# A change to a kernel

A Trainium2 kernel in Tile for eight cores. Each change is traced through the code before it is run; then its result is given, and at the end why.

## The inputs

From the reference program:

~~~python
D_MODEL = 2048
BATCH = 1
SEQ = 256
DEPTH = 1
N_META = 16
HEAD_DIM = 64
MIX_WIDTH = D_MODEL
RWKV_WIDTH = MIX_WIDTH // 2
SB_WIDTH = MIX_WIDTH - RWKV_WIDTH
RWKV_HEADS = RWKV_WIDTH // HEAD_DIM
SB_HEADS = SB_WIDTH // HEAD_DIM
DECAY_LORA = 64
ICLR_LORA = 64
GATE_LORA = 160
RWKV_COLS = 3 * RWKV_WIDTH + DECAY_LORA + ICLR_LORA + GATE_LORA
SB_COLS = 3 * SB_WIDTH
IN_COLS = RWKV_COLS + SB_COLS
D_FF = ((8 * D_MODEL // 3 + 255) // 256) * 256
CONV_WIDTH = 3
SB_BLOCK = 128
DEEPNORM_ALPHA = (2.0 * DEPTH) ** 0.25
DEEPNORM_BETA = (8.0 * DEPTH) ** -0.25
LN_EPS = 1e-5
GN_EPS = 64e-5
RMS_EPS = 1e-6
kernel_name = "hymba_rwkv7_stickbreak_deepnorm_convffn"
_first_inputs = setup_float32
_narrow_inputs = setup_float32
~~~

## The kernel

This version passes the check below.

~~~python
import math
import ml_dtypes
import numpy as np
import concourse.bass as bass
import concourse.tile as tile
from concourse import mybir
AF = mybir.ActivationFunctionType
OP = mybir.AluOpType
BF = mybir.dt.bfloat16
F32 = mybir.dt.float32
GR = [list(range(8))]
T = 272
T0 = 14
N1 = T - T0
ALPHA = 2.0 ** 0.25
LAM = math.exp(-0.5)
CH = [(0, 96), (96, 192), (192, 272)]
D_FF = 5632
FF = 704
def input_shard_spec():
    A = ("core_a", "core_b", "hbm")
    return {
        "rwkv_w0": (None, A), "rwkv_a0": (None, A), "rwkv_k_k": (None, A), "rwkv_k_a": (None, A),
        "rwkv_gn_g": (None, A), "rwkv_gn_b": (None, A), "sb_norm_g": (None, A),
        "rwkv_w2": (None, None, A), "rwkv_a2": (None, None, A), "rwkv_g2": (None, None, A),
        "rwkv_r_k": (None, A, None), "w_out": (None, None, A),
        "ffn_conv_w": (None, None, A), "ffn_conv_b": (None, A), "ffn_w_down": (None, A, None),
    }
class _Consts:
    def __init__(self):
        self.cols, self.off, self.n = [], {}, 0
    def add(self, name, a):
        b = np.zeros((128, a.shape[1]), np.float32)
        b[: a.shape[0]] = a
        self.off[name] = (self.n, a.shape[1])
        self.cols.append(b)
        self.n += a.shape[1]
    def table(self):
        return np.concatenate(self.cols, axis=1)
def _consts():
    i = np.arange(128)
    c = _Consts()
    blk = (i[:, None] // 64 == i[None, :] // 64).astype(np.float32)
    c.add("blk", blk)
    c.add("cen", np.eye(128) - blk / 64)
    c.add("blk64", blk / 64)
    c.add("ntri", -(i[:, None] >= i[None, :]).astype(np.float32))
    c.add("nones", -np.ones((128, 128)))
    s = np.arange(96)
    su = (s[:, None] < s[None, :]).astype(np.float32)
    iu = (s[:, None] <= s[None, :]).astype(np.float32)
    c.add("m4", np.concatenate([-su, iu, su, iu], axis=1))
    off = lambda m: ((s[:, None] // (2 * m) == s[None, :] // (2 * m)) & (s[:, None] // m % 2 == 1) & (s[None, :] // m % 2 == 0)).astype(np.float32)
    c.add("nm1", -off(1))
    c.add("m1t", off(1).T)
    for m in (2, 4, 8, 16, 32, 64):
        c.add("lv%d" % m, off(m) + np.eye(96))
    sel = np.zeros((128, 64))
    for p in range(128):
        for t in range(2):
            sel[p, t * 32 + 2 * (p % 16) + t] = 1
    c.add("sel", sel)
    f = _Consts()
    f.add("avg8", (i[:, None] // 8 == i[None, :] // 8) / 8.0)
    f.add("avg4", (i[:, None] % 32 == i[None, :] % 32) / 4.0)
    f.add("ones", np.ones((128, 128)))
    return c, f
def kernel(tc, ins, outs):
    _kernel(tc, ins, outs)
def _kernel(tc, ins, outs, dbg=None):
    nc = tc.nc
    V, S, G, P = nc.vector, nc.scalar, nc.gpsimd, nc.tensor
    out = outs[0]
    cb, cf = _consts()
    tab = nc.inline_tensor(cb.table().astype(ml_dtypes.bfloat16), name="ctab")
    tabf = nc.inline_tensor(cf.table().astype(np.float32), name="ftab")
    with tc.sbuf_pool(name="sb", bufs=1) as pool, tc.psum_pool(name="ps", bufs=1) as pp:
        def sb(name, shape, dt=BF, tag=None, bufs=None):
            if tag is None:
                return pool.tile(shape, dt, name=name)
            return pool.tile(shape, dt, name=name, tag=tag, bufs=bufs)
        def ps(shape=(128, 512), dt=F32, tag="ps", bufs=4):
            return pp.tile(list(shape), dt, name=tag, tag=tag, bufs=bufs)
        def dump(name, ap):
            if dbg is not None and name in dbg:
                nc.sync.dma_start(out=dbg[name][:], in_=ap)
        pid = nc.sync.partition_id()
        pidv = nc.vector.partition_id()
        pidg = nc.gpsimd.partition_id()
        X01 = sb("X01", [128, 2, 2048], tag="xf", bufs=1)
        x0, x1 = X01[:, 0, :], X01[:, 1, :]
        nc.sync.dma_start(out=x0, in_=ins["x"][0, 0:128, :])
        nc.sync.dma_start(out=x1, in_=ins["x"][0, 128:256, :])
        xm = sb("xm", [128, 256])
        nc.scalar.dma_start(out=xm[:], in_=ins["meta_tokens"][:, :].rearrange("t (c f) -> (t c) f", f=256))
        CF = sb("cf", [128, cf.n], F32)
        nc.scalar.dma_start(out=CF[:], in_=tabf[:, :])
        S.preload_act_table_set("natural_log_exp_and_others")
        w_in = ins["w_in"][0]
        wl = sb("wl", [128, 16, 288], tag="wl", bufs=1)
        nc.sync.dma_start(out=wl[:], in_=w_in[:, 3072:3360].rearrange("(k p) n -> p k n", p=128))
        W = {}
        Wall = sb("Wall", [128, 6, 16, 128], tag="big", bufs=1)
        CB = sb("cb", [128, cb.n])
        def loadw(n, o):
            W[n] = Wall[:, len(W)]
            nc.sync.dma_start(out=W[n], in_=w_in[:, bass.ds(pid * 128 + o, 128)].rearrange("(k p) n -> p k n", p=128))
        loadw("k", 1024)
        nc.sync.dma_start(out=CB[:], in_=tab[:, :])
        loadw("r", 0)
        loadw("v", 2048)
        loadw("sq", 3360)
        loadw("sk", 4384)
        loadw("sv", 5408)
        C = lambda n: CB[:, cb.off[n][0]: cb.off[n][0] + cb.off[n][1]]
        Cf = lambda n: CF[:, cf.off[n][0]: cf.off[n][0] + cf.off[n][1]]
        rA, rB, rC = sb("rA", [32, 128]), sb("rB", [32, 128]), sb("rC", [64, 128])
        idt = sb("idt", [128, 128])
        ident = idt[:]
        G.memset(ident, 1.0)
        G.affine_select(ident, ident, [[1, 128]], OP.is_equal, 0.0, base=0, channel_multiplier=-1)
        V.memset(rB[:], 0.0)
        V.memset(rC[:], 0.0)
        eps = sb("eps", [128, 4], F32)
        V.memset(eps[:, 0:1], 1e-5)
        V.memset(eps[:, 1:2], 64e-5)
        V.memset(eps[:, 2:3], 1e-6)
        V.memset(eps[:, 3:4], 8 * math.log(2.0))
        G.dma_start(out=rA[0:16, :], in_=ins["emb_ln_g"][:].rearrange("(k p) -> k p", p=128))
        G.dma_start(out=rA[16:32, :], in_=ins["emb_ln_b"][:].rearrange("(k p) -> k p", p=128))
        mu = ins["rwkv_mu"]
        G.dma_start(out=rB[0:3, :], in_=mu[0, 0:3072].rearrange("(k c) -> k c", c=1024)[:, bass.ds(pidg * 128, 128)])
        G.dma_start(out=rB[3:5, :], in_=mu[0, 3072:3328].rearrange("(k p) -> k p", p=128))
        w2a2 = sb("w2a2", [128, 128])
        G.dma_start(out=w2a2[0:64, :], in_=ins["rwkv_w2"][0])
        G.dma_start(out=w2a2[64:128, :], in_=ins["rwkv_a2"][0])
        for r, n in ((6, "rwkv_w0"), (7, "rwkv_a0"), (8, "rwkv_k_k"), (9, "rwkv_k_a")):
            G.dma_start(out=rB[r:r + 1, :], in_=ins[n][0:1, :])
        G.dma_start(out=rB[5:6, 0:32], in_=mu[0:1, 3328:3360])
        G.dma_start(out=rB[10:11, :], in_=ins["rwkv_r_k"][0:1, :, :].rearrange("a h d -> a (h d)"))
        for r, n in ((11, "rwkv_gn_g"), (12, "rwkv_gn_b"), (13, "sb_norm_g")):
            G.dma_start(out=rB[r:r + 1, :], in_=ins[n][0:1, :])
        g2 = sb("g2", [128, 2, 128])
        G.dma_start(out=g2[:, 0, :], in_=ins["rwkv_g2"][0, 0:128, :])
        G.dma_start(out=g2[0:32, 1, :], in_=ins["rwkv_g2"][0, 128:160, :])
        G.dma_start(out=rC[0:16, :], in_=ins["ln1_g"][0, :].rearrange("(k p) -> k p", p=128))
        G.dma_start(out=rC[16:32, :], in_=ins["ln1_b"][0, :].rearrange("(k p) -> k p", p=128))
        for i in range(3):
            G.dma_start(out=rC[32 + 6 * i: 37 + 6 * i, :], in_=ins["ffn_conv_w"][0, i, 0:640].rearrange("(k p) -> k p", p=128))
            G.dma_start(out=rC[37 + 6 * i: 38 + 6 * i, 0:64], in_=ins["ffn_conv_w"][0, i:i + 1, 640:704])
        G.dma_start(out=rC[50:55, :], in_=ins["ffn_conv_b"][0, 0:640].rearrange("(k p) -> k p", p=128))
        G.dma_start(out=rC[55:56, 0:64], in_=ins["ffn_conv_b"][0:1, 640:704])
        G.dma_start(out=rC[56:58, :], in_=ins["ln1_g"][0, bass.ds(pidg * 256, 256)].rearrange("(k p) -> k p", p=128))
        wo = sb("wo", [128, 16, 256])
        nc.sync.dma_start(out=wo[:], in_=ins["w_out"][0].rearrange("(k p) n -> p k n", p=128))
        wu = sb("wu", [128, 16, 1408])
        w_up = ins["ffn_w_up"][0]
        nc.sync.dma_start(out=wu[:, :, 0:704], in_=w_up[:, bass.ds(pid * FF, FF)].rearrange("(k p) n -> p k n", p=128))
        nc.sync.dma_start(out=wu[:, :, 768:1408], in_=w_up[:, bass.ds(pid * FF + D_FF, 640)].rearrange("(k p) n -> p k n", p=128))
        nc.sync.dma_start(out=wu[:, :, 704:768], in_=w_up[:, bass.ds(pid * FF + D_FF + 640, 64)].rearrange("(k p) n -> p k n", p=128))
        st = sb("st", [128, 9, 6], F32)
        mv = sb("mv", [128, 3, 2], F32)
        rstd = sb("rstd", [128, 3], F32)
        nmr = sb("nmr", [128, 3], F32)
        def rs_nm(i):
            S.activation(rstd[:, i:i + 1], mv[:, i, 1:2], AF.Ln, bias=eps[:, 0:1])
            S.activation(rstd[:, i:i + 1], rstd[:, i:i + 1], AF.Exp, scale=-0.5)
        def nrm(i, ap):
            V.scalar_tensor_tensor(nmr[:, i:i + 1], mv[:, i, 0:1], -1.0, rstd[:, i:i + 1], OP.mult, OP.mult)
            V.tensor_scalar(ap, ap, rstd[:, i:i + 1], nmr[:, i:i + 1], OP.mult, OP.add)
        V.bn_stats(st[:, 8, :], xm[:])
        V.bn_aggr(mv[:, 2, :], st[:, 8:9, :])
        me = sb("me", [128, 2], F32)
        V.tensor_copy(me[:, 0:1], mv[:, 2, 0:1])
        V.scalar_tensor_tensor(me[:, 1:2], mv[:, 2, 0:1], mv[:, 2, 0:1], mv[:, 2, 1:2], OP.mult, OP.add)
        mp = ps(tag="pz", bufs=2)
        P.matmul(mp[:, 0:2], lhsT=Cf("avg8"), rhs=me[:], start=True, stop=True)
        for c in range(4):
            V.bn_stats(st[:, c, :], x0[:, 512 * c:512 * c + 512])
        V.bn_aggr(mv[:, 0, :], st[:, 0:4, :])
        rs_nm(0)
        mm2 = sb("mm2", [128, 1], F32)
        V.tensor_copy(mv[:, 2, 0:1], mp[:, 0:1])
        V.tensor_tensor(mm2[:], mv[:, 2, 0:1], mv[:, 2, 0:1], OP.mult)
        V.tensor_tensor(mv[:, 2, 1:2], mp[:, 1:2], mm2[:], OP.subtract)
        rs_nm(2)
        for c in range(2):
            V.bn_stats(st[:, 4 + c, :], x1[:, 512 * c:512 * c + 512])
        nrm(0, x0)
        for c in range(2, 4):
            V.bn_stats(st[:, 4 + c, :], x1[:, 512 * c:512 * c + 512])
        V.bn_aggr(mv[:, 1, :], st[:, 4:8, :])
        rs_nm(1)
        S.preload_act_table_set("sigmoid_and_others")
        nrm(2, xm[:])
        rp = ps([128, 1024], BF, "pz", 2)
        P.transpose(rp[:, 0:32], rA[:], ident[0:32, 0:32])
        colA = sb("colA", [128, 32], F32)
        V.tensor_copy(colA[:], rp[:, 0:32])
        hT = sb("hT", [128, 16, T], tag="hT", bufs=1)
        pm = ps([128, 1024], BF, "pz", 2)
        for h in range(2):
            P.transpose(pm[:, 128 * h:128 * h + 128], xm[:, 128 * h:128 * h + 128], ident)
        hm = sb("hm", [128, 2, 8, 16], F32)
        gv = colA[:, 0:16].rearrange("p (c h) -> p h c", h=2)
        bv = colA[:, 16:32].rearrange("p (c h) -> p h c", h=2)
        for h in range(2):
            V.tensor_tensor(hm[:, h], pm[:, 128 * h:128 * h + 128].rearrange("p (t c) -> p c t", c=8), gv[:, h, :].unsqueeze(2).broadcast_to([128, 8, 16]), OP.mult)
            G.tensor_tensor(hT[:, h::2, 0:16], hm[:, h], bv[:, h, :].unsqueeze(2).broadcast_to([128, 8, 16]), OP.add)
        nrm(1, x1)
        pts = []
        for k4 in range(4):
            pt = ps([128, 4, 256], BF, "ps", 4)
            for kk in range(4):
                P.transpose(pt[:, kk, 0:128], x0[:, 512 * k4 + 128 * kk:512 * k4 + 128 * kk + 128], ident)
            pts.append(pt)
        for k in range(16):
            pt, kk = pts[k // 4], k % 4
            P.transpose(pt[:, kk, 128:256], x1[:, 128 * k:128 * k + 128], ident)
            if k % 2 == 0:
                V.tensor_scalar(hT[:, k, 16:T], pt[:, kk, :], colA[:, k:k + 1], colA[:, 16 + k:17 + k], OP.mult, OP.add)
            else:
                S.activation(hT[:, k, 16:T], pt[:, kk, :], AF.Identity, bias=colA[:, 16 + k:17 + k], scale=colA[:, k:k + 1])
        dump("hT", hT[:])
        rp2 = ps([128, 1024], BF, "pz", 2)
        P.transpose(rp2[:, 0:32], rB[:], ident[0:32, 0:32])
        colB = sb("colB", [128, 32], F32)
        V.tensor_copy(colB[:], rp2[:, 0:32])
        col = lambda i: colB[:, i - 64:i - 63]
        omm = sb("omm", [128, 8], F32)
        V.tensor_scalar(omm[:, 0:6], colB[:, 0:6], -1.0, 1.0, OP.mult, OP.add)
        V.tensor_scalar(omm[:, 6:7], col(73), -1.0, 1.0, OP.mult, OP.add)
        def projg(a, w, lo, n):
            for k in range(16):
                P.matmul(a[0:n, 0:T], lhsT=w[:, k, lo:lo + n], rhs=hT[:, k, :], start=k == 0, stop=k == 15)
                if k % 4 == 3:
                    yield
        def proj(w, lo, n):
            a = ps()
            for _ in projg(a, w, lo, n):
                pass
            return a
        def mix(a, i, n, name):
            t = sb(name, [128, T], F32, {"l1": "q1", "l2": "q2", "l3": "q3"}.get(name), 1)
            m = colB[0:n, i:i + 1]
            S.activation(t[0:n, :], a[0:n, 0:T], AF.Identity, scale=omm[0:n, i:i + 1])
            V.scalar_tensor_tensor(t[0:n, 1:T], a[0:n, 0:T - 1], m, t[0:n, 1:T], OP.mult, OP.add)
            return t
        yrw = sb("yrw", [128, N1])
        ysb = sb("ysb", [128, N1])
        gg = sb("gg", [128, T])
        colC = sb("colC", [128, 64], F32)
        ST = [(0, 128), (128, 256), (256, 272)]
        def side():
            qT, kT = sb("qT", [128, T]), sb("kT", [128, T])
            a = ps(tag="pz", bufs=2)
            yield from projg(a, W["sq"], 0, 128)
            S.mul(qT[:], a[:, 0:T], 0.125)
            a = ps(tag="pz", bufs=2)
            yield from projg(a, W["sk"], 0, 128)
            S.copy(kT[:], a[:, 0:T])
            vt = sb("vt", [128, 3, 128])
            for i, (s0, s1) in enumerate(ST):
                a = ps(tag="pz", bufs=2)
                for k in range(16):
                    P.matmul(a[0:s1 - s0, 0:128], lhsT=hT[:, k, s0:s1], rhs=W["sv"][:, k, :], start=k == 0, stop=k == 15)
                    if k % 8 == 7:
                        yield
                S.copy(vt[0:s1 - s0, i, :], a[0:s1 - s0, 0:128])
            lg = sb("lg", [128, 2, T])
            for j, (lo, n) in enumerate(((128, 128), (256, 32))):
                a = ps(tag="pz", bufs=2)
                yield from projg(a, wl, lo, n)
                t = mix(a, 4 + j, n, "l%d" % (2 + j))
                G.tensor_scalar(t[0:n], t[0:n], -1.0, 80.0, OP.mult, OP.min)
                S.activation(t[0:n], t[0:n], AF.Exp)
                G.tensor_scalar(t[0:n], t[0:n], 1.0, None, OP.add)
                with nc.allow_low_precision(reason="bf16 matmul operand"):
                    V.reciprocal(lg[0:n, j, :], t[0:n])
                yield
            a = ps(tag="pz", bufs=2)
            P.matmul(a[:, 0:T], lhsT=g2[:, 0, :], rhs=lg[:, 0, :], start=True, stop=False)
            P.matmul(a[:, 0:T], lhsT=g2[0:32, 1, :], rhs=lg[0:32, 1, :], start=False, stop=True)
            S.copy(gg[:], a[:, 0:T])
            a = ps([128, 1024], BF, "pz", 2)
            P.transpose(a[:, 0:64], rC[:], ident[0:64, 0:64])
            S.copy(colC[:], a[:, 0:64])
            yield
            po = ps(tag="po", bufs=1)
            for h in range(2):
                d = slice(64 * h, 64 * h + 64)
                SP = []
                for i, (s0, s1) in enumerate(ST):
                    m, n = s1 - s0, T - s0
                    z = ps(tag="pz", bufs=2)
                    P.matmul(z[0:m, 0:n], lhsT=kT[d, s0:s1], rhs=qT[d, s0:T], start=True, stop=True)
                    e = sb("e%d%d" % (h, i), [128, T], F32, "e", 2)
                    S.activation(e[0:m, 0:n], z[0:m, 0:n], AF.Abs)
                    S.activation(e[0:m, 0:n], e[0:m, 0:n], AF.Exp, scale=-1.0)
                    S.activation(e[0:m, 0:n], e[0:m, 0:n], AF.Ln, bias=1.0)
                    sp = sb("sp%d%d" % (h, i), [128, T])
                    V.scalar_tensor_tensor(sp[0:m, 0:n], z[0:m, 0:n], 0.0, e[0:m, 0:n], OP.max, OP.add)
                    G.affine_select(sp[0:m, 0:m], sp[0:m, 0:m], [[1, m]], OP.is_gt, 0.0, base=0, channel_multiplier=-1)
                    SP.append(sp)
                    yield
                AT = []
                for i, (s0, s1) in enumerate(ST):
                    m, n = s1 - s0, T - s0
                    z = ps(tag="pz", bufs=2)
                    P.matmul(z[0:m, 0:n], lhsT=kT[d, s0:s1], rhs=qT[d, s0:T], start=True, stop=False)
                    P.matmul(z[0:m, 0:n], lhsT=C("ntri")[0:m, 0:m], rhs=SP[i][0:m, 0:n], start=False, stop=i == 2)
                    for j in range(i + 1, 3):
                        j0, j1 = ST[j]
                        P.matmul(z[0:m, j0 - s0:n], lhsT=C("nones")[0:j1 - j0, 0:m], rhs=SP[j][0:j1 - j0, 0:T - j0], start=False, stop=j == 2)
                    at = sb("at%d%d" % (h, i), [128, T], BF, "at", 3)
                    S.activation(at[0:m, 0:n], z[0:m, 0:n], AF.Exp)
                    G.affine_select(at[0:m, 0:m], at[0:m, 0:m], [[1, m]], OP.is_gt, 0.0, base=0, channel_multiplier=-1)
                    AT.append(at)
                    yield
                for i, (s0, s1) in enumerate(ST):
                    m, n = s1 - s0, T - s0
                    P.matmul(po[d, s0:T], lhsT=vt[0:m, i, d], rhs=AT[i][0:m, 0:n], start=i == 0, stop=i == 2)
                yield
            osq = sb("osq", [128, T])
            S.activation(osq[:], po[:, 0:T], AF.Square)
            yield
            pv = ps(tag="pz", bufs=2)
            P.matmul(pv[:, 0:T], lhsT=C("blk64"), rhs=osq[:], start=True, stop=True)
            ors = sb("ors", [128, T], F32)
            S.activation(ors[:], pv[:, 0:T], AF.Ln, bias=eps[:, 2:3])
            S.activation(ors[:], ors[:], AF.Exp, scale=-0.5)
            V.scalar_tensor_tensor(ysb[:], po[:, T0:T], col(77), ors[:, T0:T], OP.mult, OP.mult)
            dump("ysb", ysb[:])
        sg_ = side()
        def pump(n=1):
            for _ in range(n):
                next(sg_, None)
        l1 = mix(proj(wl, 0, 128), 3, 128, "l1")
        la = sb("la", [128, T])
        S.activation(la[0:64, :], l1[0:64, :], AF.Tanh)
        V.tensor_copy(la[64:128, :], l1[64:128, :])
        ak = proj(W["k"], 0, 128)
        px = ps()
        P.matmul(px[:, 0:T], lhsT=w2a2[0:64, :], rhs=la[0:64, :], start=True, stop=True)
        sg = sb("sg", [128, T], F32)
        S.activation(sg[:], px[:, 0:T], AF.Sigmoid, bias=col(70))
        pa = ps()
        P.matmul(pa[:, 0:T], lhsT=w2a2[64:128, :], rhs=la[64:128, :], start=True, stop=True)
        aa = sb("aa", [128, T], F32)
        S.activation(aa[:], pa[:, 0:T], AF.Sigmoid, bias=col(71))
        S.preload_act_table_set("natural_log_exp_and_others")
        km = mix(ak, 1, 128, "km")
        ksq = sb("ksq", [128, T])
        S.activation(ksq[:], km[:], AF.Square, scale=col(72))
        NC = 3
        cs = sb("cs", [128, 290], F32)
        V.memset(cs[:, 0:1], 0.0)
        V.memset(cs[:, T + 1:290], 0.0)
        V.tensor_tensor_scan(cs[:, 1:T + 1], sg[:], sg[:], 0.0, OP.add, OP.bypass)
        mid = sb("mid", [128, 4], F32)
        for c, (a, b) in enumerate(CH):
            V.tensor_copy(mid[:, c:c + 1], cs[:, (a + b) // 2:(a + b) // 2 + 1])
        csm = sb("csm", [128, 2, 288], F32)
        mb = mid[:, 0:3].unsqueeze(2).broadcast_to([128, 3, 96])
        V.tensor_tensor(csm[:, 1, :].rearrange("p (c t) -> p c t", c=3), cs[:, 1:289].rearrange("p (c t) -> p c t", c=3), mb, OP.subtract)
        V.tensor_tensor(csm[:, 0, :].rearrange("p (c t) -> p c t", c=3), cs[:, 0:288].rearrange("p (c t) -> p c t", c=3), mb, OP.subtract)
        ff = sb("ff", [128, 2], F32)
        V.tensor_tensor(ff[:], mid[:, 1:3], mid[:, 0:2], OP.subtract)
        Ew, Ei, Ep = sb("Ew", [128, T], F32, "q5", 1), sb("Ei", [128, T], F32, "q6", 1), sb("Ep", [128, T], F32, "q7", 1)
        S.activation(Ei[:], csm[:, 1, 0:T], AF.Exp, scale=LAM)
        S.activation(Ep[:], csm[:, 0, 0:T], AF.Exp, scale=-LAM)
        S.activation(Ew[:], csm[:, 1, 0:T], AF.Exp, scale=-LAM)
        S.activation(ff[:], ff[:], AF.Exp, scale=-LAM)
        ar = proj(W["r"], 0, 128)
        pk = ps()
        P.matmul(pk[:, 0:T], lhsT=C("blk"), rhs=ksq[:], start=True, stop=True)
        rn = sb("rn", [128, T], F32, "q1", 1)
        V.tensor_scalar(rn[:], pk[:, 0:T], 1e-24, 65536.0, OP.max, OP.mult)
        S.activation(rn[:], rn[:], AF.Ln)
        S.activation(rn[:], rn[:], AF.Exp, scale=-0.5, bias=eps[:, 3:4])
        t1 = sb("t1", [128, T], F32)
        G.tensor_scalar(t1[:], aa[:], col(73), omm[:, 6:7], OP.mult, OP.add)
        kp = sb("kp", [128, T], F32)
        G.tensor_tensor(kp[:], km[:], t1[:], OP.mult)
        rm = mix(ar, 0, 128, "rm")
        kkn = sb("kkn", [128, T], F32)
        KR = sb("KR", [128, 2, T])
        BK = sb("BK", [128, 2, T])
        V.scalar_tensor_tensor(kkn[:], km[:], col(72), rn[:], OP.mult, OP.mult)
        V.tensor_tensor(KR[:, 0, :], kkn[:], Ep[:], OP.mult)
        V.tensor_tensor(aa[:], aa[:], Ei[:], OP.mult)
        V.tensor_tensor(BK[:, 0, :], kkn[:], aa[:], OP.mult)
        V.tensor_tensor(KR[:, 1, :], rm[:], Ew[:], OP.mult)
        V.tensor_tensor(BK[:, 1, :], kp[:], Ei[:], OP.mult)
        av_ = proj(W["v"], 0, 128)
        vm32 = mix(av_, 2, 128, "vm32")
        vm = sb("vm", [128, T])
        G.tensor_copy(vm[:], vm32[:])
        rk = sb("rk", [128, T])
        G.tensor_tensor(rk[:], rm[:], kp[:], OP.mult)
        rkw = sb("rkw", [128, 128])
        G.tensor_scalar(rkw[:], C("blk"), col(74), None, OP.mult)
        m4 = C("m4")
        GA, X, NI, TK = [], [], [], []
        for c, (a, b) in enumerate(CH):
            n = b - a
            ga = sb("ga%d" % c, [96, 2, 4, 96])
            xx = sb("xx%d" % c, [96, 2, 2, 96])
            ni = sb("ni%d" % c, [96, 2, 96])
            for h in range(2):
                d = slice(64 * h, 64 * h + 64)
                pq = ps()
                P.matmul(pq[0:n, 0:2 * n], lhsT=BK[d, 0, a:b], rhs=KR[d, :, a:b], start=True, stop=True)
                P.matmul(pq[0:n, 2 * n:4 * n], lhsT=BK[d, 1, a:b], rhs=KR[d, :, a:b], start=True, stop=True)
                V.tensor_tensor(ga[0:n, h, :, 0:n], pq[0:n, 0:4 * n].rearrange("p (g t) -> p g t", g=4), m4[0:n].rearrange("p (g t) -> p g t", g=4)[:, :, 0:n], OP.mult)
                pc = ps()
                P.matmul(pc[0:n, 0:n], lhsT=KR[d, 0, a:b], rhs=BK[d, 0, a:b], start=True, stop=True)
                V.tensor_tensor(xx[0:n, h, 0, 0:n], pc[0:n, 0:n], C("nm1")[0:n, 0:n], OP.mult)
            idb = ident[0:n, 0:n].unsqueeze(1).broadcast_to([n, 2, n])
            V.tensor_tensor(xx[0:n, :, 1, 0:n], ga[0:n, :, 0, 0:n], C("m1t")[0:n, 0:n].unsqueeze(1).broadcast_to([n, 2, n]), OP.mult)
            for z in range(2):
                G.tensor_tensor(xx[0:n, :, z, 0:n], xx[0:n, :, z, 0:n], idb, OP.add)
            G.tensor_tensor(ni[0:n, :, 0:n], ga[0:n, :, 0, 0:n], idb, OP.add)
            GA.append(ga); X.append(xx); NI.append(ni)
            pump(2)
        for c, (a, b) in enumerate(CH):
            n = b - a
            pt = ps([128, 1024], BF)
            P.transpose(pt[0:n, 0:128], vm[:, a:b], ident)
            P.transpose(pt[0:n, 128:256], BK[:, 0, a:b], ident)
            P.transpose(pt[0:n, 256:384], BK[:, 1, a:b], ident)
            tk = sb("tk%d" % c, [96, 3, 128])
            S.copy(tk[0:n].rearrange("p a b -> p (a b)"), pt[0:n, 0:384])
            TK.append(tk)
        for m in (2, 4, 8, 16, 32, 64):
            PB = []
            for c, (a, b) in enumerate(CH):
                n = b - a
                pq = ps()
                for h in range(2):
                    P.matmul(pq[0:n, h * n:h * n + n], lhsT=NI[c][0:n, h, 0:n], rhs=X[c][0:n, h, 0, 0:n], start=True, stop=True)
                pbt = sb("pb%d_%d" % (m, c), [96, 2, 96], BF, "pb%d" % c, 2)
                V.tensor_tensor(pbt[0:n, :, 0:n], pq[0:n, 0:2 * n].rearrange("p (h t) -> p h t", h=2), C("lv%d" % m)[0:n, 0:n].unsqueeze(1).broadcast_to([n, 2, n]), OP.mult)
                PB.append(pbt)
            pump(2)
            for c, (a, b) in enumerate(CH):
                n = b - a
                pbt = PB[c]
                pr = ps()
                for h in range(2):
                    P.matmul(pr[0:n, h * 2 * n:h * 2 * n + n], lhsT=X[c][0:n, h, 1, 0:n], rhs=pbt[0:n, h, 0:n], start=True, stop=True)
                    P.matmul(pr[0:n, h * 2 * n + n:h * 2 * n + 2 * n], lhsT=pbt[0:n, h, 0:n], rhs=X[c][0:n, h, 1, 0:n], start=True, stop=True)
                xn_ = sb("x%d_%d" % (m, c), [96, 2, 2, 96], BF, "xl%d" % c, 2)
                src = pr[0:n, 0:4 * n].rearrange("p (h z t) -> p h z t", h=2, z=2)
                (S.copy if c != 1 else V.tensor_copy)(xn_[0:n, :, :, 0:n], src)
                X[c] = xn_
            pump(2)
        pb = ps()
        P.matmul(pb[:, 0:T], lhsT=rkw[:], rhs=rk[:], start=True, stop=True)
        bon = sb("bon", [128, T], F32)
        V.tensor_tensor(bon[:], pb[:, 0:T], vm32[:], OP.mult)
        py = ps(tag="py", bufs=1)
        Sst = None
        for c, (a, b) in enumerate(CH):
            n = b - a
            pr = ps()
            for h in range(2):
                d = slice(64 * h, 64 * h + 64)
                P.matmul(pr[0:n, d], lhsT=GA[c][0:n, h, 2, 0:n], rhs=TK[c][0:n, 0, d], start=h == 0, stop=c == 0 and h == 1)
            if c:
                P.matmul(pr[0:n, 0:128], lhsT=KR[:, 0, a:b], rhs=Sst[:], start=False, stop=True)
            rh = sb("rh%d" % c, [96, 128])
            V.tensor_copy(rh[0:n, :], pr[0:n, 0:128])
            pu = ps()
            for h in range(2):
                d = slice(64 * h, 64 * h + 64)
                P.matmul(pu[0:n, d], lhsT=X[c][0:n, h, 1, 0:n], rhs=rh[0:n, d], start=True, stop=True)
            u = sb("u%d" % c, [96, 128])
            V.tensor_scalar(u[0:n, :], pu[0:n, 0:128], -1.0, None, OP.mult)
            for h in range(2):
                d = slice(64 * h, 64 * h + 64)
                P.matmul(py[d, a:b], lhsT=TK[c][0:n, 0, d], rhs=GA[c][0:n, h, 3, 0:n], start=True, stop=False)
                P.matmul(py[d, a:b], lhsT=u[0:n, d], rhs=GA[c][0:n, h, 1, 0:n], start=False, stop=c == 0)
            if c:
                P.matmul(py[:, a:b], lhsT=Sst[:], rhs=KR[:, 1, a:b], start=False, stop=True)
            if c < 2:
                pS = ps()
                P.matmul(pS[:, 0:128], lhsT=TK[c][0:n, 2, :], rhs=TK[c][0:n, 0, :], start=True, stop=False)
                P.matmul(pS[:, 0:128], lhsT=TK[c][0:n, 1, :], rhs=u[0:n, :], start=False, stop=True)
                s2 = sb("S%d" % c, [128, 128])
                if c == 0:
                    V.scalar_tensor_tensor(s2[:], pS[:, 0:128], ff[:, 0:1], C("blk"), OP.mult, OP.mult)
                else:
                    sf = sb("sf", [128, 128], F32)
                    V.scalar_tensor_tensor(sf[:], pS[:, 0:128], ff[:, c:c + 1], C("blk"), OP.mult, OP.mult)
                    V.scalar_tensor_tensor(s2[:], Sst[:], ff[:, c:c + 1], sf[:], OP.mult, OP.add)
                Sst = s2
        pump(100)
        yb = sb("yb", [128, T])
        S.copy(yb[:], py[:, 0:T])
        dump("yb", yb[:])
        pc = ps()
        P.matmul(pc[:, 0:T], lhsT=C("cen"), rhs=yb[:], start=True, stop=True)
        ysq = sb("ysq", [128, T])
        S.activation(ysq[:], pc[:, 0:T], AF.Square)
        pv = ps()
        P.matmul(pv[:, 0:T], lhsT=C("blk64"), rhs=ysq[:], start=True, stop=True)
        grs = sb("grs", [128, T], F32, "q2", 1)
        S.activation(grs[:], pv[:, 0:T], AF.Ln, bias=eps[:, 1:2])
        S.activation(grs[:], grs[:], AF.Exp, scale=-0.5)
        gt = sb("gt", [128, T], F32, "q3", 1)
        V.scalar_tensor_tensor(gt[:], pc[:, 0:T], col(75), grs[:], OP.mult, OP.mult)
        V.scalar_tensor_tensor(gt[:], gt[:], col(76), bon[:], OP.add, OP.add)
        V.tensor_tensor(yrw[:], gt[:, T0:T], gg[:, T0:T], OP.mult)
        dump("yrw", yrw[:])
        ES = sb("ES", [128, 2, 8, N1], tag="es", bufs=1)
        esb, erw = ES[:, 0], ES[:, 1]
        def allgather(dst, src, pat="R p f -> S p R f"):
            with tc.collective(replica_groups=GR, shared_outs=[dst], sems=1) as cc:
                (r,) = cc.sems
                inc = cc.remote_dma_broadcast_einops(dst, src, remote_sem=r, repeat=pat)
                cc.wait_inc(r, inc, acquire=[dst])
        with tc.collective(replica_groups=GR, shared_outs=[esb, erw], sems=2) as cc:
            r1_, r2_ = cc.sems
            i1 = cc.remote_dma_broadcast_einops(esb, ysb[:], remote_sem=r1_, repeat="R p f -> S p R f")
            i2 = cc.remote_dma_broadcast_einops(erw, yrw[:], remote_sem=r2_, repeat="R p f -> S p R f")
            cc.wait_inc(r1_, i1, acquire=[esb])
            cc.wait_inc(r2_, i2, acquire=[erw])
        wd = sb("wd", [128, 6, 2048], tag="big", bufs=1)
        nc.sync.dma_start(out=wd[:, 0:5, :], in_=ins["ffn_w_down"][0, 0:640, :].rearrange("(k p) n -> p k n", p=128))
        nc.sync.dma_start(out=wd[0:64, 5, :], in_=ins["ffn_w_down"][0, 640:704, :])
        bc = {}
        for n in ("ln1_g", "ln1_b", "ln2_g", "ln2_b"):
            bc[n] = sb("bc_" + n, [128, 512])
            for g in range(4):
                nc.sync.dma_start(out=bc[n][32 * g:32 * g + 32, :], in_=ins[n][0:1, 512 * g:512 * g + 512].broadcast_to([32, 512]))
        U = sb("U", [128, 8, 2, N1 + 2], tag="wl", bufs=1)
        V.tensor_copy(U[:, :, :, N1:N1 + 1], colC[:, 0:16].rearrange("p (r m) -> p r m", m=2).unsqueeze(3))
        V.tensor_copy(U[:, :, :, N1 + 1:N1 + 2], colC[:, 16:32].rearrange("p (r m) -> p r m", m=2).unsqueeze(3))
        ub, uq, ug = sb("ub", [128, 2, N1]), sb("uq", [128, 2, N1]), sb("ug", [128, 2, N1])
        hown = sb("hown", [128, 2, N1])
        V.tensor_copy(hown[:], hT[:, bass.ds(pidv * 2, 2), T0:T])
        for m in range(2):
            a = ps()
            for k in list(range(8, 16)) + list(range(8)):
                src = erw[:, k, :] if k < 8 else esb[:, k - 8, :]
                P.matmul(a[:, 0:N1], lhsT=wo[:, k, 128 * m:128 * m + 128], rhs=src, start=k == 8, stop=k == 7)
            V.scalar_tensor_tensor(ub[:, m, :], hown[:, m, :], ALPHA, a[:, 0:N1], OP.mult, OP.add)
            S.activation(uq[:, m, :], ub[:, m, :], AF.Square)
            V.tensor_scalar(ug[:, m, :], ub[:, m, :], colC[:, 56 + m:57 + m], None, OP.mult)
        onesb = sb("onesb", [128, 1])
        V.memset(onesb[:], 1.0)
        strow = sb("strow", [1, 2 * N1], F32)
        for i, t in enumerate((ub, uq)):
            a = ps()
            for m in range(2):
                P.matmul(a[0:1, 0:N1], lhsT=onesb[:], rhs=t[:, m, :], start=m == 0, stop=m == 1)
            S.copy(strow[:, i * N1:(i + 1) * N1], a[0:1, 0:N1])
        S8 = sb("S8", [8, 2 * N1], F32)
        allgather(U[:, :, :, 0:N1], ug[:], "R p m f -> S p R m f")
        allgather(S8[:], strow[:], "R p f -> S (R p) f")
        p1, p2 = ps(), ps()
        P.matmul(p1[:, 0:N1], lhsT=Cf("ones")[0:8, :], rhs=S8[:, 0:N1], start=True, stop=True)
        P.matmul(p2[:, 0:N1], lhsT=Cf("ones")[0:8, :], rhs=S8[:, N1:2 * N1], start=True, stop=True)
        mean, rs1, mr1 = sb("mean", [128, T], F32, "q5", 1)[:, 0:N1], sb("rs1", [128, T], F32, "q6", 1)[:, 0:N1], sb("mr1", [128, T], F32, "q7", 1)[:, 0:N1]
        S.mul(mean[:], p1[:, 0:N1], 1.0 / 2048)
        S.activation(mr1[:], mean[:], AF.Square)
        V.scalar_tensor_tensor(rs1[:], p2[:, 0:N1], 1.0 / 2048, mr1[:], OP.mult, OP.subtract)
        V.tensor_scalar(rs1[:], rs1[:], 0.0, 1e-5, OP.max, OP.add)
        S.activation(rs1[:], rs1[:], AF.Ln)
        S.activation(rs1[:], rs1[:], AF.Exp, scale=-0.5)
        V.tensor_tensor(mr1[:], mean[:], rs1[:], OP.mult)
        uo = sb("uo", [128, 16, 32])
        V.tensor_copy(uo[:], U[:].rearrange("p r m f -> p (r m) f")[:, :, bass.ds(pidv * 32 + 2, 32)])
        ro = sb("ro", [1, 2, 4, 32], F32)
        for g in range(4):
            V.tensor_copy(ro[:, 0, g, :], rs1[0:1, bass.ds(pidv * 32 + 2, 32)])
            V.tensor_copy(ro[:, 1, g, :], mr1[0:1, bass.ds(pidv * 32 + 2, 32)])
        pr = ps()
        for z in range(2):
            P.matmul(pr[:, z:z + 1], lhsT=ro[:, z].rearrange("p g t -> p (g t)"), rhs=Cf("ones")[0:1, 0:1], start=True, stop=True)
        rsc = sb("rsc", [128, 2], F32)
        V.tensor_copy(rsc[:, 0:1], pr[:, 0:1])
        V.tensor_scalar(rsc[:, 1:2], pr[:, 1:2], -ALPHA, None, OP.mult)
        pr = ps()
        for g in range(4):
            for j in range(4):
                P.matmul(pr[32 * g:32 * g + 32, 128 * j:128 * j + 128], lhsT=uo[:, 4 * g + j, :], rhs=ident, start=True, stop=True)
        res = sb("res", [128, 512], F32)
        V.tensor_scalar(res[:], pr[:], rsc[:, 0:1], ALPHA, OP.mult, OP.mult)
        V.scalar_tensor_tensor(res[:], bc["ln1_g"][:], rsc[:, 1:2], res[:], OP.mult, OP.add)
        V.scalar_tensor_tensor(res[:], bc["ln1_b"][:], ALPHA, res[:], OP.mult, OP.add)
        dump("res", res[:])
        wsum = sb("wsum", [128, 6], F32)
        cw = lambda i, t: colC[:, 32 + 6 * i + t: 33 + 6 * i + t]
        V.tensor_tensor(wsum[:], colC[:, 32:38], colC[:, 38:44], OP.add)
        V.tensor_tensor(wsum[:], wsum[:], colC[:, 44:50], OP.add)
        act = sb("act", [128, 6, 256])
        Uk = U[:].rearrange("p r m f -> p (r m) f")
        def up(lo):
            a = ps()
            for k in range(16):
                P.matmul(a[:, 0:N1 + 2], lhsT=wu[:, k, lo:lo + 128], rhs=Uk[:, k, :], start=k == 0, stop=k == 15)
            return a
        for t in (5, 0, 1, 2, 3, 4):
            n = 64 if t == 5 else 128
            pg_ = up(640 if t == 5 else 128 * t)
            pv_ = pg_ if t == 5 else up(768 + 128 * t)
            go, vo = slice(0, n), (slice(64, 128) if t == 5 else slice(0, 128))
            cc_ = sb("cc%d" % t, [128, 4], F32)
            V.tensor_scalar(cc_[0:n, 0:1], pg_[go, N1:N1 + 1], -1.0, None, OP.mult)
            V.scalar_tensor_tensor(cc_[0:n, 1:2], pg_[go, N1 + 1:N1 + 2], wsum[0:n, t:t + 1], colC[0:n, 50 + t:51 + t], OP.mult, OP.add)
            V.tensor_scalar(cc_[0:n, 2:3], pv_[vo, N1:N1 + 1], -1.0, None, OP.mult)
            V.tensor_copy(cc_[0:n, 3:4], pv_[vo, N1 + 1:N1 + 2])
            gt_ = sb("gt%d" % t, [128, N1], F32, "fgt", 2)
            V.tensor_tensor(gt_[0:n], pg_[go, 0:N1], rs1[0:n], OP.mult)
            V.scalar_tensor_tensor(gt_[0:n], mr1[0:n], cc_[0:n, 0:1], gt_[0:n], OP.mult, OP.add)
            sv_ = sb("sv%d" % t, [128, 256], F32, "fsv", 2)
            S.activation(sv_[0:n], gt_[0:n, 0:256], AF.Copy, scale=cw(0, t)[0:n])
            V.scalar_tensor_tensor(sv_[0:n], gt_[0:n, 1:257], cw(1, t)[0:n], sv_[0:n], OP.mult, OP.add)
            V.scalar_tensor_tensor(sv_[0:n], gt_[0:n, 2:258], cw(2, t)[0:n], sv_[0:n], OP.mult, OP.add)
            sl_ = sb("sl%d" % t, [128, 256], F32, "fsl", 2)
            S.activation(sl_[0:n], sv_[0:n], AF.Silu, bias=cc_[0:n, 1:2])
            vt_ = sb("vt%d" % t, [128, 256], F32, "fvt", 2)
            V.tensor_tensor(vt_[0:n], pv_[vo, 2:N1], rs1[0:n, 2:N1], OP.mult)
            V.scalar_tensor_tensor(vt_[0:n], mr1[0:n, 2:N1], cc_[0:n, 2:3], vt_[0:n], OP.mult, OP.add)
            V.scalar_tensor_tensor(act[0:n, t, :], vt_[0:n], cc_[0:n, 3:4], sl_[0:n], OP.add, OP.mult)
        dump("act", act[:])
        av = act[:].rearrange("p k (m t) -> p k t m", t=2)
        wv = wd[:].rearrange("p k (g j c) -> p k j g c", g=4, j=4)
        ss = sb("ss", [128, 512], F32)
        st2 = sb("st2", [128, 4, 6], F32)
        sel = C("sel").rearrange("p (t m) -> p t m", t=2)
        PA = sb("PA", [128, 4, 2, 512], tag="hT", bufs=1)
        RE = sb("RE", [128, 4, 2, 512], tag="es", bufs=1)
        for j in range(4):
            part, recv = PA[:, j], RE[:, j]
            for t in range(2):
                a = ps()
                for i, k in enumerate((5, 0, 1, 2, 3, 4)):
                    n = 64 if k == 5 else 128
                    P.matmul(a[:], lhsT=av[0:n, k, t], rhs=wv[0:n, k, j], start=i == 0, stop=i == 5)
                (V.tensor_copy if t else S.copy)(part[:, t, :], a[:])
            with tc.collective(replica_groups=GR, shared_outs=[recv], sems=1) as cc:
                (r,) = cc.sems
                inc = cc.remote_dma_broadcast_einops(recv, part, remote_sem=r, rearrange="R (S i) t c -> S (R i) t c", sizes={"S": 8, "i": 16})
                cc.wait_inc(r, inc, acquire=[recv])
            rd = ps()
            for g in range(4):
                for t in range(2):
                    P.matmul(rd[32 * g:32 * g + 32, 0:128], lhsT=sel[:, t, :], rhs=recv[:, t, 128 * g:128 * g + 128], start=t == 0, stop=t == 1)
            V.tensor_tensor(ss[:, 128 * j:128 * j + 128], rd[:, 0:128], res[:, 128 * j:128 * j + 128], OP.add)
            V.bn_stats(st2[:, j, :], ss[:, 128 * j:128 * j + 128])
        mv2 = sb("mv2", [128, 2], F32)
        V.bn_aggr(mv2[:], st2[:])
        V.scalar_tensor_tensor(mv2[:, 1:2], mv2[:, 0:1], mv2[:, 0:1], mv2[:, 1:2], OP.mult, OP.add)
        a = ps()
        P.matmul(a[:, 0:2], lhsT=Cf("avg4"), rhs=mv2[:], start=True, stop=True)
        f4 = sb("f4", [128, 4], F32)
        V.tensor_copy(f4[:, 0:2], a[:, 0:2])
        V.scalar_tensor_tensor(f4[:, 2:3], f4[:, 0:1], f4[:, 0:1], f4[:, 1:2], OP.mult, OP.subtract)
        V.tensor_scalar(f4[:, 2:3], f4[:, 2:3], -1.0, 0.0, OP.mult, OP.max)
        S.activation(f4[:, 2:3], f4[:, 2:3], AF.Ln, bias=eps[:, 0:1])
        S.activation(f4[:, 2:3], f4[:, 2:3], AF.Exp, scale=-0.5)
        V.tensor_scalar(ss[:], ss[:], f4[:, 0:1], f4[:, 2:3], OP.subtract, OP.mult)
        V.tensor_tensor(ss[:], ss[:], bc["ln2_g"][:], OP.mult)
        yo = sb("yo", [128, 512])
        V.tensor_tensor(yo[:], ss[:], bc["ln2_b"][:], OP.add)
        fin = sb("fin", [128, 8, 512], tag="xf", bufs=1)
        allgather(fin[:], yo[:])
        ov = out[0].rearrange("(r t) (g c) -> g t r c", r=8, g=4)
        for g in range(4):
            (nc.sync if g % 2 else nc.scalar).dma_start(out=ov[g], in_=fin[32 * g:32 * g + 32, :, :])
~~~

## The check

Each version is built for the chip and then run in the instruction-level simulator with its race detector on. The run must end, and the outputs must be finite and agree with the reference within bounds. A version can fail by a data race, a semaphore race, a deadlock, NaN or inf, wrong values, a read of memory that it has not written, or a refusal by the build. The simulator fills memory that was never written with NaN and refuses most reads of bytes that still belong to an earlier tile. Tile gives a tile its slot at its first write; tiles of one tag take their slots in the order in which the code first writes them, while other ready work may be reordered; a deadlock over slots is found when the kernel is built.

## Change 1, to the kernel above

~~~diff
--- before.py
+++ after.py
@@ -92,7 +92,10 @@
         nc.sync.dma_start(out=x0, in_=ins["x"][0, 0:128, :])
         nc.sync.dma_start(out=x1, in_=ins["x"][0, 128:256, :])
         xm = sb("xm", [128, 256])
+        rA, rB, rC, rD = sb("rA", [32, 128]), sb("rB", [32, 128]), sb("rC", [64, 128]), sb("rD", [32, 128])
         nc.scalar.dma_start(out=xm[:], in_=ins["meta_tokens"][:, :].rearrange("t (c f) -> (t c) f", f=256))
+        nc.scalar.dma_start(out=rA[0:16, :], in_=ins["emb_ln_g"][:].rearrange("(k p) -> k p", p=128))
+        nc.scalar.dma_start(out=rA[16:32, :], in_=ins["emb_ln_b"][:].rearrange("(k p) -> k p", p=128))
         CF = sb("cf", [128, cf.n], F32)
         nc.scalar.dma_start(out=CF[:], in_=tabf[:, :])
         S.preload_act_table_set("natural_log_exp_and_others")
@@ -105,6 +108,29 @@
         def loadw(n, o):
             W[n] = Wall[:, len(W)]
             nc.sync.dma_start(out=W[n], in_=w_in[:, bass.ds(pid * 128 + o, 128)].rearrange("(k p) n -> p k n", p=128))
+        C = lambda n: CB[:, cb.off[n][0]: cb.off[n][0] + cb.off[n][1]]
+        Cf = lambda n: CF[:, cf.off[n][0]: cf.off[n][0] + cf.off[n][1]]
+        idt = sb("idt", [128, 128])
+        ident = idt[:]
+        G.memset(ident, 1.0)
+        G.affine_select(ident, ident, [[1, 128]], OP.is_equal, 0.0, base=0, channel_multiplier=-1)
+        V.memset(rB[:], 0.0)
+        V.memset(rC[:], 0.0)
+        V.memset(rD[:], 0.0)
+        eps = sb("eps", [128, 4], F32)
+        V.memset(eps[:, 0:1], 1e-5)
+        V.memset(eps[:, 1:2], 64e-5)
+        V.memset(eps[:, 2:3], 1e-6)
+        V.memset(eps[:, 3:4], 8 * math.log(2.0))
+        mu = ins["rwkv_mu"]
+        w2a2 = sb("w2a2", [128, 128])
+        G.dma_start(out=rB[0:3, :], in_=mu[0, 0:3072].rearrange("(k c) -> k c", c=1024)[:, bass.ds(pidg * 128, 128)])
+        G.dma_start(out=rB[3:5, :], in_=mu[0, 3072:3328].rearrange("(k p) -> k p", p=128))
+        for r, n in ((5, "rwkv_w0"), (6, "rwkv_a0"), (7, "rwkv_k_k"), (8, "rwkv_k_a")):
+            G.dma_start(out=rB[r:r + 1, :], in_=ins[n][0:1, :])
+        G.dma_start(out=w2a2[0:64, :], in_=ins["rwkv_w2"][0])
+        G.dma_start(out=w2a2[64:128, :], in_=ins["rwkv_a2"][0])
+        G.memset(Wall[0:1, 0, 0, 0:1], 0.0)
         loadw("k", 1024)
         nc.sync.dma_start(out=CB[:], in_=tab[:, :])
         loadw("r", 0)
@@ -112,34 +138,10 @@
         loadw("sq", 3360)
         loadw("sk", 4384)
         loadw("sv", 5408)
-        C = lambda n: CB[:, cb.off[n][0]: cb.off[n][0] + cb.off[n][1]]
-        Cf = lambda n: CF[:, cf.off[n][0]: cf.off[n][0] + cf.off[n][1]]
-        rA, rB, rC = sb("rA", [32, 128]), sb("rB", [32, 128]), sb("rC", [64, 128])
-        idt = sb("idt", [128, 128])
-        ident = idt[:]
-        G.memset(ident, 1.0)
-        G.affine_select(ident, ident, [[1, 128]], OP.is_equal, 0.0, base=0, channel_multiplier=-1)
-        V.memset(rB[:], 0.0)
-        V.memset(rC[:], 0.0)
-        eps = sb("eps", [128, 4], F32)
-        V.memset(eps[:, 0:1], 1e-5)
-        V.memset(eps[:, 1:2], 64e-5)
-        V.memset(eps[:, 2:3], 1e-6)
-        V.memset(eps[:, 3:4], 8 * math.log(2.0))
-        G.dma_start(out=rA[0:16, :], in_=ins["emb_ln_g"][:].rearrange("(k p) -> k p", p=128))
-        G.dma_start(out=rA[16:32, :], in_=ins["emb_ln_b"][:].rearrange("(k p) -> k p", p=128))
-        mu = ins["rwkv_mu"]
-        G.dma_start(out=rB[0:3, :], in_=mu[0, 0:3072].rearrange("(k c) -> k c", c=1024)[:, bass.ds(pidg * 128, 128)])
-        G.dma_start(out=rB[3:5, :], in_=mu[0, 3072:3328].rearrange("(k p) -> k p", p=128))
-        w2a2 = sb("w2a2", [128, 128])
-        G.dma_start(out=w2a2[0:64, :], in_=ins["rwkv_w2"][0])
-        G.dma_start(out=w2a2[64:128, :], in_=ins["rwkv_a2"][0])
-        for r, n in ((6, "rwkv_w0"), (7, "rwkv_a0"), (8, "rwkv_k_k"), (9, "rwkv_k_a")):
-            G.dma_start(out=rB[r:r + 1, :], in_=ins[n][0:1, :])
-        G.dma_start(out=rB[5:6, 0:32], in_=mu[0:1, 3328:3360])
-        G.dma_start(out=rB[10:11, :], in_=ins["rwkv_r_k"][0:1, :, :].rearrange("a h d -> a (h d)"))
-        for r, n in ((11, "rwkv_gn_g"), (12, "rwkv_gn_b"), (13, "sb_norm_g")):
-            G.dma_start(out=rB[r:r + 1, :], in_=ins[n][0:1, :])
+        G.dma_start(out=rD[0:1, :], in_=ins["rwkv_r_k"][0:1, :, :].rearrange("a h d -> a (h d)"))
+        for r, n in ((1, "rwkv_gn_g"), (2, "rwkv_gn_b"), (3, "sb_norm_g")):
+            G.dma_start(out=rD[r:r + 1, :], in_=ins[n][0:1, :])
+        G.dma_start(out=rD[4:5, 0:32], in_=mu[0:1, 3328:3360])
         g2 = sb("g2", [128, 2, 128])
         G.dma_start(out=g2[:, 0, :], in_=ins["rwkv_g2"][0, 0:128, :])
         G.dma_start(out=g2[0:32, 1, :], in_=ins["rwkv_g2"][0, 128:160, :])
@@ -168,6 +170,10 @@
         def nrm(i, ap):
             V.scalar_tensor_tensor(nmr[:, i:i + 1], mv[:, i, 0:1], -1.0, rstd[:, i:i + 1], OP.mult, OP.mult)
             V.tensor_scalar(ap, ap, rstd[:, i:i + 1], nmr[:, i:i + 1], OP.mult, OP.add)
+        for c in range(4):
+            V.bn_stats(st[:, c, :], x0[:, 512 * c:512 * c + 512])
+        V.bn_aggr(mv[:, 0, :], st[:, 0:4, :])
+        rs_nm(0)
         V.bn_stats(st[:, 8, :], xm[:])
         V.bn_aggr(mv[:, 2, :], st[:, 8:9, :])
         me = sb("me", [128, 2], F32)
@@ -175,10 +181,6 @@
         V.scalar_tensor_tensor(me[:, 1:2], mv[:, 2, 0:1], mv[:, 2, 0:1], mv[:, 2, 1:2], OP.mult, OP.add)
         mp = ps(tag="pz", bufs=2)
         P.matmul(mp[:, 0:2], lhsT=Cf("avg8"), rhs=me[:], start=True, stop=True)
-        for c in range(4):
-            V.bn_stats(st[:, c, :], x0[:, 512 * c:512 * c + 512])
-        V.bn_aggr(mv[:, 0, :], st[:, 0:4, :])
-        rs_nm(0)
         mm2 = sb("mm2", [128, 1], F32)
         V.tensor_copy(mv[:, 2, 0:1], mp[:, 0:1])
         V.tensor_tensor(mm2[:], mv[:, 2, 0:1], mv[:, 2, 0:1], OP.mult)
@@ -226,10 +228,9 @@
         P.transpose(rp2[:, 0:32], rB[:], ident[0:32, 0:32])
         colB = sb("colB", [128, 32], F32)
         V.tensor_copy(colB[:], rp2[:, 0:32])
-        col = lambda i: colB[:, i - 64:i - 63]
         omm = sb("omm", [128, 8], F32)
-        V.tensor_scalar(omm[:, 0:6], colB[:, 0:6], -1.0, 1.0, OP.mult, OP.add)
-        V.tensor_scalar(omm[:, 6:7], col(73), -1.0, 1.0, OP.mult, OP.add)
+        V.tensor_scalar(omm[:, 0:5], colB[:, 0:5], -1.0, 1.0, OP.mult, OP.add)
+        V.tensor_scalar(omm[:, 6:7], colB[:, 8:9], -1.0, 1.0, OP.mult, OP.add)
         def projg(a, w, lo, n):
             for k in range(16):
                 P.matmul(a[0:n, 0:T], lhsT=w[:, k, lo:lo + n], rhs=hT[:, k, :], start=k == 0, stop=k == 15)
@@ -240,9 +241,10 @@
             for _ in projg(a, w, lo, n):
                 pass
             return a
+        colD = sb("colD", [128, 32], F32)
         def mix(a, i, n, name):
             t = sb(name, [128, T], F32, {"l1": "q1", "l2": "q2", "l3": "q3"}.get(name), 1)
-            m = colB[0:n, i:i + 1]
+            m = colB[0:n, i:i + 1] if i < 5 else colD[0:n, 4:5]
             S.activation(t[0:n, :], a[0:n, 0:T], AF.Identity, scale=omm[0:n, i:i + 1])
             V.scalar_tensor_tensor(t[0:n, 1:T], a[0:n, 0:T - 1], m, t[0:n, 1:T], OP.mult, OP.add)
             return t
@@ -252,6 +254,10 @@
         colC = sb("colC", [128, 64], F32)
         ST = [(0, 128), (128, 256), (256, 272)]
         def side():
+            a = ps([128, 1024], BF, "pz", 2)
+            P.transpose(a[:, 0:32], rD[:], ident[0:32, 0:32])
+            V.tensor_copy(colD[:], a[:, 0:32])
+            V.tensor_scalar(omm[:, 5:6], colD[:, 4:5], -1.0, 1.0, OP.mult, OP.add)
             qT, kT = sb("qT", [128, T]), sb("kT", [128, T])
             a = ps(tag="pz", bufs=2)
             yield from projg(a, W["sq"], 0, 128)
@@ -329,7 +335,7 @@
             ors = sb("ors", [128, T], F32)
             S.activation(ors[:], pv[:, 0:T], AF.Ln, bias=eps[:, 2:3])
             S.activation(ors[:], ors[:], AF.Exp, scale=-0.5)
-            V.scalar_tensor_tensor(ysb[:], po[:, T0:T], col(77), ors[:, T0:T], OP.mult, OP.mult)
+            V.scalar_tensor_tensor(ysb[:], po[:, T0:T], colD[:, 3:4], ors[:, T0:T], OP.mult, OP.mult)
             dump("ysb", ysb[:])
         sg_ = side()
         def pump(n=1):
@@ -343,15 +349,15 @@
         px = ps()
         P.matmul(px[:, 0:T], lhsT=w2a2[0:64, :], rhs=la[0:64, :], start=True, stop=True)
         sg = sb("sg", [128, T], F32)
-        S.activation(sg[:], px[:, 0:T], AF.Sigmoid, bias=col(70))
+        S.activation(sg[:], px[:, 0:T], AF.Sigmoid, bias=colB[:, 5:6])
         pa = ps()
         P.matmul(pa[:, 0:T], lhsT=w2a2[64:128, :], rhs=la[64:128, :], start=True, stop=True)
         aa = sb("aa", [128, T], F32)
-        S.activation(aa[:], pa[:, 0:T], AF.Sigmoid, bias=col(71))
+        S.activation(aa[:], pa[:, 0:T], AF.Sigmoid, bias=colB[:, 6:7])
         S.preload_act_table_set("natural_log_exp_and_others")
         km = mix(ak, 1, 128, "km")
         ksq = sb("ksq", [128, T])
-        S.activation(ksq[:], km[:], AF.Square, scale=col(72))
+        S.activation(ksq[:], km[:], AF.Square, scale=colB[:, 7:8])
         NC = 3
         cs = sb("cs", [128, 290], F32)
         V.memset(cs[:, 0:1], 0.0)
@@ -379,14 +385,14 @@
         S.activation(rn[:], rn[:], AF.Ln)
         S.activation(rn[:], rn[:], AF.Exp, scale=-0.5, bias=eps[:, 3:4])
         t1 = sb("t1", [128, T], F32)
-        G.tensor_scalar(t1[:], aa[:], col(73), omm[:, 6:7], OP.mult, OP.add)
+        G.tensor_scalar(t1[:], aa[:], colB[:, 8:9], omm[:, 6:7], OP.mult, OP.add)
         kp = sb("kp", [128, T], F32)
         G.tensor_tensor(kp[:], km[:], t1[:], OP.mult)
         rm = mix(ar, 0, 128, "rm")
         kkn = sb("kkn", [128, T], F32)
         KR = sb("KR", [128, 2, T])
         BK = sb("BK", [128, 2, T])
-        V.scalar_tensor_tensor(kkn[:], km[:], col(72), rn[:], OP.mult, OP.mult)
+        V.scalar_tensor_tensor(kkn[:], km[:], colB[:, 7:8], rn[:], OP.mult, OP.mult)
         V.tensor_tensor(KR[:, 0, :], kkn[:], Ep[:], OP.mult)
         V.tensor_tensor(aa[:], aa[:], Ei[:], OP.mult)
         V.tensor_tensor(BK[:, 0, :], kkn[:], aa[:], OP.mult)
@@ -398,8 +404,6 @@
         G.tensor_copy(vm[:], vm32[:])
         rk = sb("rk", [128, T])
         G.tensor_tensor(rk[:], rm[:], kp[:], OP.mult)
-        rkw = sb("rkw", [128, 128])
-        G.tensor_scalar(rkw[:], C("blk"), col(74), None, OP.mult)
         m4 = C("m4")
         GA, X, NI, TK = [], [], [], []
         for c, (a, b) in enumerate(CH):
@@ -455,6 +459,8 @@
                 (S.copy if c != 1 else V.tensor_copy)(xn_[0:n, :, :, 0:n], src)
                 X[c] = xn_
             pump(2)
+        rkw = sb("rkw", [128, 128])
+        G.tensor_scalar(rkw[:], C("blk"), colD[:, 0:1], None, OP.mult)
         pb = ps()
         P.matmul(pb[:, 0:T], lhsT=rkw[:], rhs=rk[:], start=True, stop=True)
         bon = sb("bon", [128, T], F32)
@@ -509,8 +515,8 @@
         S.activation(grs[:], pv[:, 0:T], AF.Ln, bias=eps[:, 1:2])
         S.activation(grs[:], grs[:], AF.Exp, scale=-0.5)
         gt = sb("gt", [128, T], F32, "q3", 1)
-        V.scalar_tensor_tensor(gt[:], pc[:, 0:T], col(75), grs[:], OP.mult, OP.mult)
-        V.scalar_tensor_tensor(gt[:], gt[:], col(76), bon[:], OP.add, OP.add)
+        V.scalar_tensor_tensor(gt[:], pc[:, 0:T], colD[:, 1:2], grs[:], OP.mult, OP.mult)
+        V.scalar_tensor_tensor(gt[:], gt[:], colD[:, 2:3], bon[:], OP.add, OP.add)
         V.tensor_tensor(yrw[:], gt[:, T0:T], gg[:, T0:T], OP.mult)
         dump("yrw", yrw[:])
         ES = sb("ES", [128, 2, 8, N1], tag="es", bufs=1)
~~~

### Trace

1. The diff, in order.
   - Hunk 1: `rA`, `rB`, `rC` are allocated earlier and `rD` [32,128] is new. The two `rA` loads move from the Pool queue to the scalar queue.
   - Hunk 2: `C`, `Cf`, `ident`, the memsets, `eps`, `mu`, `w2a2` and the `rB` loads move before `loadw("k")`. Rows 5 to 8 of `rB` get new contents, and a one-element `G.memset` on `Wall` is new.
   - Hunk 3: rows 0 to 4 of `rD` are loaded, and the old block goes.
   - Hunks 4 and 5: the x0 statistics and `rs_nm(0)` move before the xm statistics.
   - Hunk 6: `col` is removed and `omm` is filled in columns 0:5 and 6.
   - Hunk 7: `colD` [128,32] F32 is new and `mix` selects by `i < 5`.
   - Hunk 8: `side()` begins with a transpose of `rD` in tag `pz`, a copy to `colD`, and `omm[:, 5:6]`.
   - Remaining hunks: `col(...)` becomes `colB` or `colD` columns, and `rkw` moves after the level loop.

2. Is every parameter column renumbered consistently? `rB[0:3]` takes mu for r, k, v. `rB[3:5]` takes mu 3072:3328, two rows of 128. The loop then puts w0 at 5, a0 at 6, k_k at 7, k_a at 8.
   - The reads: `bias=colB[:, 5:6]` on `px` (w2 product, w0), `colB[:, 6:7]` on `pa` (a0), `colB[:, 7:8]` twice where col(72) stood (old row 8, k_k), `colB[:, 8:9]` in `t1` and in `omm[:, 6:7]` (old row 9, k_a).
   - For `rD`: r_k 0, gn_g 1, gn_b 2, sb_norm_g 3, mu tail 4. The reads are `colD[:, 0:1]` in `rkw`, 1:2 and 2:3 in `gt`, 3:4 in `ysb`, 4:5 in `mix` and in `omm[:, 5:6]`.
   - Old col(74), (75), (76), (77) were rows 10 to 13: r_k, gn_g, gn_b, sb_norm_g. Each name lands on its own value, and no `col(` is left in the printed hunks or in the other lines of the kernel.

3. Can `colD` be read before it is written? Its writer is `V.tensor_copy(colD[:], a[:, 0:32])` in `side()`, a generator, so that line is issued only at the first `next`. The first `next` comes from `pump(2)` at the end of trip c=0 of the GA loop.
   - Calls of `mix` before that use i = 3 (l1), 1 (km), 0 (rm), 2 (vm32); all take the `colB` branch.
   - Inside `side()`, j=0 calls `mix` with i=4, still `colB`; j=1 uses i=5, after the generator's opening lines.
   - `rkw` in its old place stood ahead of the first pump and would have come too early. Its new line follows the level loop, so the writer is traced first. `ysb` is late in `side()`, and `gt` comes after `pump(100)`. Every read follows the write in trace order, hence gets a tracked dependency.

4. `omm` column 5: the early line writes 0:5, then column 6. The only reader of column 5 is `omm[0:n, i:i + 1]` with i=5, n=32, in `side()`. Its writer `V.tensor_scalar(omm[:, 5:6], colD[:, 4:5], ...)` runs on the first trip. Column 7 is never read, as before.

5. Are the transposes fed with written bytes? `V.memset(rD[:], 0.0)` covers all 32 rows, and the DMAs overwrite rows 0 to 4, row 4 in 0:32 only. The transpose `P.transpose(a[:, 0:32], rD[:], ident[0:32, 0:32])` therefore sees zeros elsewhere. `colD[0:32, 4]` holds mu 3328:3360, matching n=32. `rB` keeps its full memset, so rows 9 to 31 are zero. `rA` has no memset, but 0:16 and 16:32 are both loaded on the scalar queue before `P.transpose(rp[:, 0:32], rA[:], ...)` in trace order. `rC` is zeroed before its later DMAs.

6. The new `pz` tile: does the extra slot use cycle? The order by first write is mp, rp, pm, rp2, then the `rD` transpose, then sq, sk, and so on, with two slots. The new tile takes mp's and pm's slot; pm's last readers are the `hm` products, far earlier. Its own only reader is the copy into `colD`, which waits on nothing later. The sq tile takes rp2's slot, released after the `colB` copy. The sk tile takes the `rD` tile's slot, freed by that Vector copy. No later instruction is needed for any of these releases, so no cycle forms. The tile is [128,1024] bf16, 2 KiB, one bank, and the transpose of bf16 writes bf16 with 32 columns, an even unit-step run.

7. `G.memset(Wall[0:1, 0, 0, 0:1], 0.0)` is the first write of `Wall`, so it takes the slot in tag `big`. Its element lies in `W["k"]` = `Wall[:, 0]`, whose DMA on sync then has a write-after-write dependency on Pool, which Tile tracks. Does Pool wait on sync in turn? The Pool work before it is `ident`, the `rB` and `w2a2` loads; the `rB` loads wait only on `V.memset(rB[:], 0.0)`, which waits on nothing. Sync blocks at most for those. The DMA overwrites the zero with the weight, so no value is spoiled. `loadw` still indexes `Wall[:, len(W)]`, 0 to 5, and the memset leaves `W` unchanged. GpSimd writing SBUF is legal.

8. The moved statistics: `rs_nm(0)` reads `mv[:, 0, 1:2]` after the `bn_aggr` of slots 0:4, and `eps` is written before. The xm part uses `st` slot 8 and `mv[:, 2]`, disjoint. `nrm(0, x0)` still follows both. `x1` uses slots 4 to 7. Only order changes.

9. Space: does `rD` (256 B) plus `colD` (128 B) fit? Per partition, the largest are wu 45056, big 24576, wl 9216, hT 8704, es 8256, xf 8192, wo 8192.
   - Adding in code order: 57744 through wo, 102800 with wu, 113092 through omm, 171916 through ysq, 180172 with es, 199822 through cc, 211222 through yo.
   - Rounding each tile to 32 B adds about 618, giving 211840, and 384 more gives 212224.
   - The Trainium skill's SBUF page gives about 208 KiB usable, about 212800 B. About 600 B remain. Allocations hidden in the builder are not printed, so this is the thinnest margin, but the sum is inside.

10. New operands: `G.tensor_scalar(rkw[:], C("blk"), colD[:, 0:1], ...)` has SBUF operands and an F32 pointer scalar, so GpSimd meets no PSUM. `V.scalar_tensor_tensor(gt[:], pc[:, 0:T], colD[:, 1:2], grs[:], ...)` keeps one PSUM tensor; the `ysb` line likewise has only `po`. All start at partition 0, so no quadrant mismatch arises. `rkw` is written before the `pb` matmul that reads it. The cross-engine edges Vector to Pool and DMA to PE are Tile's to emit.

11. Weighing: no index, order or slot fault was found. The riskiest new access is the read of `colD` through `mix` with i=5 and through `rkw`; the opening `V.tensor_copy(colD[:], a[:, 0:32])` of `side()`, reached by the first `pump(2)`, closes it. The remaining doubt is the narrow SBUF margin. The forecast is that the version passes.

Verdict before the run: it passes the check (chance of passing: 91 in 100).

### Result

The version passed the check.

## Why change 1 passed

A near version read memory that it had not written, or went out of bounds:

~~~text
concourse.bass_interp.WorkerFailure: Worker process crashed during simulation: 1 (exit code 1), 2 (exit code 1), 3 (exit code 1), 4 (exit code 1), 5 (exit code 1), 6 (exit code 1), 7 (exit code 1), 8 (exit code 1)
Worker 1 raised RuntimeError: Attempt to read data for sbuf tensor colD_287 (id: 33) accessed memory that's uninitialized
(The other workers' errors are in this exception's `raised`, and on stderr.)
~~~

From that version to this one:

~~~diff
--- before.py
+++ after.py
@@ -405,6 +405,4 @@
         rk = sb("rk", [128, T])
         G.tensor_tensor(rk[:], rm[:], kp[:], OP.mult)
-        rkw = sb("rkw", [128, 128])
-        G.tensor_scalar(rkw[:], C("blk"), colD[:, 0:1], None, OP.mult)
         m4 = C("m4")
         GA, X, NI, TK = [], [], [], []
@@ -462,4 +460,6 @@
                 X[c] = xn_
             pump(2)
+        rkw = sb("rkw", [128, 128])
+        G.tensor_scalar(rkw[:], C("blk"), colD[:, 0:1], None, OP.mult)
         pb = ps()
         P.matmul(pb[:, 0:T], lhsT=rkw[:], rhs=rk[:], start=True, stop=True)
~~~

`colD` has one writer, `V.tensor_copy(colD[:], a[:, 0:32])`. It stands at the top of the generator `side()`, so it is issued only at the first `next`, in the `pump(2)` that ends trip c = 0 of the GA loop.

Any reader written ahead of that call would find bytes that no earlier instruction writes, and Tile would have no write to order it behind. This version moves the one such reader, `G.tensor_scalar(rkw[:], C("blk"), colD[:, 0:1], None, OP.mult)`, below the loop over m = 2 to 64. `pump(2)` has run many times by then, and the only use of `rkw`, the `pb` matmul, follows at once.

The near version issued that line just before `m4 = C("m4")`, ahead of every pump. Its message, "sbuf tensor colD_287 (id: 33) accessed memory that's uninitialized", names the tile but not the reader. Since the two versions differ only in the place of the two `rkw` lines, and this one passed, the reader is that `tensor_scalar`.

The other readers also stay behind the write. `mix` reads `colD` only for i = 5, inside `side()`; its earlier calls use i = 3, 1, 0 and 2. `ysb` is late in `side()`, and `gt` follows `pump(100)`.

The deciding rule, that memory never written is refused on a read such as this `tensor_scalar`'s, comes from the check and the message.

On a chip. No chip run of this version is shown, and a pass in the simulator leaves that open.

The trace in hindsight. The forecast was right. Step 3 decided it: it placed the writer of `colD` at the first `pump(2)` and found that `rkw` "in its old place stood ahead of the first pump and would have come too early", which fits the near version's message. The byte totals of step 9 recount to the same figures: 211222, plus 618 of rounding, plus 384, gives 212224, which leaves about 600 of about 212800. The pass settles the doubt about unseen allocations, since this version was built, and also the `pz` slots of step 6 and the order of Pool and sync in step 7. No step rested on a guess for its finding.

To carry over. When a tile's only write moves into a Python generator, find the first `next` that issues it and check that every reader of that tile is written after that call, including readers outside the generator.
